# A change to a kernel

A Trainium2 kernel in Tile for eight cores. Each change is traced through the code before it is run; then its result is given, and at the end why.

## The inputs

From the reference program:

~~~python
D_MODEL = 1024
BATCH = 1
SEQ = 1024
DEPTH = 2
LRU_WIDTH = D_MODEL
LRU_BLOCKS = 8
LRU_BLOCK = LRU_WIDTH // LRU_BLOCKS
CONV_WIDTH = 4
LRU_C = 8.0
HEAD_DIM = 64
N_Q_HEADS = D_MODEL // HEAD_DIM
N_KV_HEADS = 2
GQA_GROUP = N_Q_HEADS // N_KV_HEADS
ATTN_WIDTH = N_Q_HEADS * HEAD_DIM
KV_WIDTH = N_KV_HEADS * HEAD_DIM
WINDOW = 128
REL_BUCKETS = 32
REL_MAX_DIST = 128
CHUNK = 128
GMLP_WIDTH = 2 * D_MODEL
GMLP_GROUPS = 8
GMLP_GROUP_DIM = GMLP_WIDTH // GMLP_GROUPS
EPS = 1e-6
N_EVEN = (DEPTH + 1) // 2
N_ODD = DEPTH // 2
IN_A_SPLITS = (LRU_WIDTH, LRU_WIDTH, ATTN_WIDTH, KV_WIDTH, KV_WIDTH, ATTN_WIDTH)
IN_A_WIDTH = sum(IN_A_SPLITS)
OUT_A_WIDTH = LRU_WIDTH + ATTN_WIDTH
IN_C_WIDTH = 3 * GMLP_WIDTH
kernel_name = "hybrid_rglru_swa_sink_chunked_gmlp"
~~~

The reference program's inputs, by name, type and shape, before any split over the cores:

~~~text
x: bfloat16 [1, 1024, 1024]
norm_a: bfloat16 [1, 1024]
w_in_a: bfloat16 [1, 1024, 4352]
conv_w: bfloat16 [1, 4, 1024]
conv_b: bfloat16 [1, 1024]
gate_a_w: bfloat16 [1, 8, 128, 128]
gate_a_b: bfloat16 [1, 1024]
gate_x_w: bfloat16 [1, 8, 128, 128]
gate_x_b: bfloat16 [1, 1024]
lru_lambda: bfloat16 [1, 1024]
q_norm_g: bfloat16 [1, 64]
k_norm_g: bfloat16 [1, 64]
sinks: bfloat16 [1, 16]
w_out_a: bfloat16 [1, 2048, 1024]
rel_bias: bfloat16 [32, 16]
norm_c: bfloat16 [1, 1024]
w_in_c: bfloat16 [1, 1024, 6144]
ln_v_g: bfloat16 [1, 2048]
ln_v_b: bfloat16 [1, 2048]
spatial_w: bfloat16 [1, 8, 128, 128]
spatial_b: bfloat16 [1, 8, 128]
w_out_c: bfloat16 [1, 2048, 1024]
~~~

## The kernel

This version passes the check below.

~~~python
import math
import numpy as np
import ml_dtypes
from concourse import mybir
import concourse.bass as bass
from concourse.replica_groups import get_cc_xor_peer_info
BF = mybir.dt.bfloat16
F32 = mybir.dt.float32
F16 = mybir.dt.float16
ALU = mybir.AluOpType
ACT = mybir.ActivationFunctionType
AX = mybir.AxisListType
EPS = 1e-6
GROUPS = [list(range(8))]
EIGHT = ("core_a", "core_b", "hbm")
def input_shard_spec():
    return {
        "conv_w": (None, None, EIGHT),
        "conv_b": (None, EIGHT),
        "gate_a_w": (None, EIGHT, None, None),
        "gate_a_b": (None, EIGHT),
        "gate_x_w": (None, EIGHT, None, None),
        "gate_x_b": (None, EIGHT),
        "lru_lambda": (None, EIGHT),
        "ln_v_g": (None, "hbm"),
        "ln_v_b": (None, "hbm"),
        "spatial_w": (None, "hbm", None, None),
        "spatial_b": (None, "hbm", None),
    }
def _tables():
    ident = np.eye(128, dtype=np.float32)
    anti = ident[::-1]
    causal = np.triu(np.ones((128, 128), np.float32))
    consts = np.concatenate([ident, anti, causal], 1)
    w = np.arange(384)
    dist = w - 127
    ok = (dist >= 0) & (dist < 128)
    d = np.where(ok, dist, 0)
    df = np.maximum(d, 1).astype(np.float32)
    large = 16 + (np.log(df / np.float32(16)) / np.float32(math.log(8.0)) * 16).astype(np.int32)
    bucket = np.where(d < 16, d, np.minimum(large, 31))
    hot = np.zeros((33, 384), np.float32)
    hot[bucket[ok], w[ok]] = -1.0
    hot[32, ~ok] = -1.0
    first = np.zeros((8, 1), np.float32)
    first[0] = 1e9
    return consts.astype(ml_dtypes.bfloat16), hot.astype(ml_dtypes.bfloat16), first
def kernel(tc, ins, outs):
    nc = tc.nc
    out = outs[0]
    ins = {k: v[:] for k, v in ins.items()}
    consts_np, hot_np, first_np = _tables()
    consts_d = nc.inline_tensor(consts_np, name="tab_consts")
    hot_d = nc.inline_tensor(hot_np, name="tab_hot")
    first_d = nc.inline_tensor(first_np, name="tab_first")
    V, S, T, P = nc.vector, nc.scalar, nc.tensor, nc.gpsimd
    with tc.sbuf_pool(name="per", bufs=1) as per:
        def st(shape, dt, name):
            return per.tile(shape, dt, name=name)
        stream = []
        DATA = mybir.DependencyInfo(mybir.DependencyClass.Sync, mybir.DependencyReason.DATA)
        def load(dst, src, after=None):
            i = nc.sync.dma_start(out=dst, in_=src)
            if len(stream) >= 4:
                tc.add_manual_dep(i.ins, stream[-4].ins.name, DATA, reason="throttle")
            if after is not None:
                tc.add_manual_dep(i.ins, after.ins.name, DATA, reason="behind the gather")
            stream.append(i)
        E = mybir.EngineType
        man = tc.manual_schedule(engines={E.PE, E.DVE, E.Activation, E.Pool, E.SP})
        man.__enter__()
        x_own = st([128, 1024], BF, "x_own")
        xr = ins["x"][0]
        for arm in tc.SwitchCoreId([E.SP], n=128):
            row = arm.logical % 8 * 128
            nc.sync.dma_start(out=x_own[:], in_=xr[row:row + 128, :])
        woa = [per.tile([128, 2, 1024], BF, name=f"woa{i}", tag=f"woa{i}") for i in range(8)]
        def wslot(name, i):
            return per.tile([128, 8, 512], BF, name=name, tag=f"wic{i}")
        wts = st([128, 4, 128], BF, "wts")
        brow = st([128, 4, 128], BF, "brow")
        ncg = st([128, 8], F32, "ncg")
        ident = st([128, 384], BF, "ident")
        recvL = st([128, 8, 128], BF, "recvL")
        recvA = st([128, 8, 128], BF, "recvA")
        I128 = ident[:, 0:128]
        J128 = ident[:, 128:256]
        causT = ident[:, 256:384]
        S.dma_start(out=ident[:], in_=consts_d[:])
        zero = st([128, 512], BF, "zero")
        V.memset(zero[:], 0.0)
        ready = st([128, 1], F32, "ready")
        S.activation(ready[:], zero[:, 0:1], ACT.Sqrt)
        pool_a_cm = tc.sbuf_pool(name="pa", bufs=1)
        pa = pool_a_cm.__enter__()
        ps_cm = tc.psum_pool(name="psa", bufs=1)
        ps = ps_cm.__enter__()
        def at(shape, dt, name, bufs=1, tag=None):
            return pa.tile(shape, dt, name=name, bufs=bufs, tag=tag or name)
        def bank(dt=F32):
            return ps.tile([128, 512 if dt == F32 else 1024], dt, name="s", tag="s", bufs=4)
        def wide():
            return ps.tile([128, 1024], F32, name="w", tag="w", bufs=2)
        hT = [at([128, 2, 8, 128], F16, f"hT{q}") for q in range(4)]
        kvx = at([128, 384], F16, "kvx")
        recvG = at([128, 8, 128], BF, "recvG")
        coll = tc.collective(replica_groups=GROUPS, shared_outs=[*(t[:] for t in hT), recvL[:], recvG[:], kvx[:]], sems=7, stream="a")
        cc = coll.__enter__()
        w_in = ins["w_in_a"][0].rearrange("(k p) n -> p k n", p=128)
        wkv = at([128, 8, 256], BF, "wkv")
        for q in range(2):
            load(wkv[:, q * 4:q * 4 + 4, :], w_in[:, q * 4:q * 4 + 4, 3072:3328])
        pid = nc.sync.partition_id()
        par = pid % 2
        pm = at([128, 1], F32, "pm")
        wq = [wslot("wq0", 8), wslot("wq1", 0)]
        wa = at([128, 3, 8, 128], BF, "wa")
        def load_q(n, parts, after=None):
            for q in parts:
                load(wq[n][:, 2 * q:2 * q + 2], w_in[:, 2 * q:2 * q + 2, 2048 + n * 512:2560 + n * 512], after)
        def load_a(i, off, after=None):
            load(wa[:, i], w_in[:, :, bass.ds(pid * 128 + off, 128)], after)
        load_q(0, [0, 1])
        load_a(0, 0)
        prm = at([128, 24], BF, "prm")
        nat = at([8, 128], BF, "nat")
        S.dma_start(out=nat[:], in_=ins["norm_a"][0].rearrange("(k p) -> k p", p=128))
        S.dma_start(out=prm[:, 23:24], in_=ins["lru_lambda"].rearrange("o p -> p o"))
        relb = at([33, 16], BF, "relb")
        hot = at([33, 384], BF, "hot")
        V.memset(relb[32:33, :], -1e9)
        P.dma_start(out=relb[0:32, :], in_=ins["rel_bias"])
        P.dma_start(out=hot[:], in_=hot_d[:])
        gw = at([128, 256], BF, "gw")
        gqk = at([128, 2, 64], BF, "gqk")
        P.dma_start(out=gqk[:, 0], in_=ins["q_norm_g"].broadcast_to([128, 64]))
        P.dma_start(out=gqk[:, 1], in_=ins["k_norm_g"].broadcast_to([128, 64]))
        prf = at([128, 8], F32, "prf")
        epst = st([128, 3], F32, "epst")
        V.memset(epst[:, 2:3], -0.5)
        six = st([128, 1], F32, "six")
        V.memset(six[:], 1.0 / 16)
        V.memset(epst[:, 0:1], EPS)
        V.memset(epst[:, 1:2], 64 * EPS)
        pna = bank()
        warm = wide()
        for i in range(11):
            T.matmul(warm[:, 0:512], lhsT=zero[:, 0:128], rhs=zero[:], start=True, stop=True)
            if i == 7:
                T.matmul(pna[:, 0:8], lhsT=nat[:], rhs=I128[0:8, 0:8], start=True, stop=True)
        def norm_rows(x):
            sq = at([128, 1024], BF, "sq", 1, "t2k")
            ssx = at([128, 2], F32, "ssx")
            rsx = at([128, 1], F32, "rsx")
            S.activation(sq[:, 0:512], x[:, 0:512], ACT.Square, accum_out=ssx[:, 0:1])
            V.tensor_tensor_reduce(sq[:, 512:1024], x[:, 512:1024], x[:, 512:1024], 1.0, 1024 * EPS, ALU.mult, ALU.add, ssx[:, 1:2])
            S.activation(rsx[:], ssx[:, 0:1], ACT.Sqrt, bias=ssx[:, 1:2])
            V.reciprocal(rsx[:], rsx[:])
            return rsx
        def norm_diag(rsx):
            dgx = at([128, 128], BF, "dgx")
            V.tensor_scalar(dgx[:], I128, rsx[:], None, ALU.mult)
            return dgx
        def norm_mm(x, dgx, pt, q, n):
            for k in range(n):
                kk = q * n + k
                T.matmul(pt[:, k, :], lhsT=x[:, kk * 128:(kk + 1) * 128], rhs=dgx[:], start=(k == 0), stop=(k == n - 1))
        prl = at([128, 16], F32, "prl")
        s2 = at([128, 1], F32, "s2")
        l1 = at([128, 1], F32, "l1")
        l2 = at([128, 1], F32, "l2")
        hba = at([128, 2], F32, "hba")
        gf = at([128, 64], F32, "gf")
        snkf = at([128, 16], F32, "snkf")
        dg = at([128, 4, 128], BF, "dg")
        def derive_lambda():
            V.tensor_copy(prl[:, 15:16], prm[:, 23:24])
            lam = prl[:, 15:16]
            V.tensor_scalar(l1[:], lam, -1.0, None, ALU.mult)
            V.tensor_tensor(l2[:], l1[:], lam, ALU.min)
            S.activation(l2[:], l2[:], ACT.Exp)
            S.activation(l2[:], l2[:], ACT.Ln, bias=1.0)
            S.activation(ready[:], zero[:, 0:1], ACT.Tanh)
        def derive_rates():
            V.scalar_tensor_tensor(s2[:], l1[:], 0.0, l2[:], ALU.max, ALU.add)
            V.tensor_scalar(s2[:], s2[:], -4.0, None, ALU.mult)
        def derive_conv():
            V.tensor_copy(prl[:, 8:15], prm[:, 16:23])
            V.tensor_scalar(hba[:], prl[:, 13:15], 0.5, None, ALU.mult)
            for k in range(4):
                V.tensor_scalar(dg[:, k, :], I128, prl[:, 8 + k:9 + k], None, ALU.mult)
        def derive_late():
            V.tensor_copy(prl[:, 0:8], prm[:, 8:16])
            V.tensor_scalar(snkf[:], snk[:], -1.0, None, ALU.mult)
            V.tensor_copy(ncg[:], prl[:, 0:8])
        hi_o = at([128, 8, 128], F16, "hi_o")
        vt = at([128, 2, 2, 72], F16, "vt")
        V.memset(vt[:, :, :, 64:65], 2.0)
        zaT = at([128, 3 + 1024], BF, "zaT")
        V.memset(zaT[:, 0:3], 0.0)
        rso = norm_rows(x_own)
        for i, nm in enumerate(["conv_b", "gate_a_b", "gate_x_b"]):
            S.dma_start(out=prm[:, 20 + i:21 + i], in_=ins[nm].rearrange("o p -> p o"))
        S.dma_start(out=prm[:, 16:20], in_=ins["conv_w"][0].rearrange("w p -> p w"))
        dgo = norm_diag(rso)
        V.tensor_scalar(prf[:], pna[:, 0:8], 32.0, None, ALU.mult)
        pto = [bank()[:, 0:256].rearrange("p (k t) -> p k t", k=2) for _ in range(4)]
        for q in range(4):
            norm_mm(x_own, dgo, pto[q], q, 2)
            ks = slice(2 * q, 2 * q + 2)
            last_hi = V.tensor_tensor(hi_o[:, ks, :], pto[q], prf[:, ks].unsqueeze(2).broadcast_to([128, 2, 128]), ALU.mult)
            sl = hT[q][:]
            inc = cc.remote_dma_broadcast_einops(sl, hi_o[:, ks, :], remote_sem=cc.sems[q], repeat="R p k t -> S p k R t")
            cc.wait_inc(cc.sems[q], inc, acquire=[sl])
        def queries_mm(pq, n, ks):
            for k in ks:
                T.matmul(pq, lhsT=hi_o[:, k, :], rhs=wq[n][:, k, :], start=(k == 0), stop=(k == 7))
        pf = wide()
        T.matmul(pf[0:16, 0:384], lhsT=relb[:], rhs=hot[:], start=True, stop=True)
        fb = at([16, 384], BF, "fb")
        fd = nc.dram_tensor("bias_rows", [16, 384], BF)
        i16 = at([128, 128], F16, "i16")
        V.tensor_copy(fb[:], pf[0:16, 0:384])
        V.tensor_copy(i16[:], I128)
        load_q(0, [2, 3], last_hi)
        nc.sync.dma_start(out=gw[:, 0:128], in_=ins["gate_a_w"][0, 0])
        nc.sync.dma_start(out=gw[:, 128:256], in_=ins["gate_x_w"][0, 0])
        load_a(1, 1024)
        P.dma_start(out=fd[:], in_=fb[:])
        snk = at([128, 16], BF, "snk")
        P.dma_start(out=snk[:], in_=ins["sinks"][0:1, :].broadcast_to([128, 16]))
        P.dma_start(out=prm[:, 8:16], in_=ins["norm_c"][0].rearrange("(k p) -> p k", p=128))
        wsn = at([128, 4, 128], BF, "wsn")
        nc.sync.dma_start(out=pm[:], in_=first_d[bass.ds(pid, 1), :].broadcast_to([128, 1]))
        bias = at([128, 16, 256], BF, "bias")
        fap = fd[:]
        def load_bias(q):
            load(bias[:, 4 * q:4 * q + 4], bass.AP(fap.tensor, q * 4 * 384, [[1, 128], [384, 4], [1, 256]]))
        load_bias(0)
        load_q(1, [0, 1, 2, 3])
        load_bias(1)
        load_a(2, 3328)
        load_bias(2)
        load_bias(3)
        def bias_mask(q, eng=V):
            eng.tensor_scalar(bias[:, 4 * q:4 * q + 4, 128:256], bias[:, 4 * q:4 * q + 4, 128:256], pm[:], None, ALU.add)
        w_oa = ins["w_out_a"][0].rearrange("(k p) n -> p k n", p=128)
        w_ic = ins["w_in_c"][0].rearrange("(k p) n -> p k n", p=128)
        w_oc = ins["w_out_c"][0].rearrange("(k p) n -> p k n", p=128)
        for i in range(8):
            for q in range(2):
                load(woa[i][:, q], w_oa[:, 2 * i + q])
        wic = {}
        def load_c(nm, slot, base, c):
            t = wslot(f"wc_{nm}{c}", slot)
            wic[nm, c] = t
            for q in range(4):
                load(t[:, 2 * q:2 * q + 2], w_ic[:, 2 * q:2 * q + 2, bass.ds(par * 1024 + base + c * 512, 512)])
        kT = at([128, 2, 256], F16, "kT")
        def norm_sq(src, heads):
            w = heads * 64
            sqk = at([128, 512], F32, "sqk", 1, "t2k") if heads == 8 else at([128, 128], F32, "sqk2")
            S.activation(sqk[:, 0:w], src, ACT.Square)
            return sqk
        def norm_red(sqk, heads):
            w = heads * 64
            ss = at([128, 8], F32, "ss", 2)
            V.tensor_reduce(ss[:, 0:heads], sqk[:, 0:w].rearrange("p (a b) -> p a b", a=heads), AX.X, ALU.add)
            V.tensor_scalar(ss[:, 0:heads], ss[:, 0:heads], 64 * EPS, 2.0 ** -20, ALU.add, ALU.mult)
            P.tensor_tensor(ss[:, 0:heads], ss[:, 0:heads], epst[:, 2:3].broadcast_to([128, heads]), ALU.pow)
            return ss[:, 0:heads].unsqueeze(2).broadcast_to([128, heads, 64])
        def inv_norm(src, heads):
            return norm_red(norm_sq(src, heads), heads)
        def keys_hi(hi):
            pk = bank()
            for k in range(8):
                T.matmul(pk[:, 0:256], lhsT=hi[:, k, :], rhs=wkv[:, k, :], start=(k == 0), stop=(k == 7))
            return pk
        def keys_norm(pk, slot):
            rs = inv_norm(pk[:, 0:128], 2)
            kg = at([128, 2, 64], F32, "kg")
            kvs = at([128, 384], F16, "kvs")
            kh = kvs[:, 0:256].rearrange("p (g a d) -> p g a d", g=2, a=2)
            S.copy(kvs[:, 256:384], pk[:, 128:256])
            V.tensor_tensor(kg[:], pk[:, 0:128].rearrange("p (g d) -> p g d", g=2), gf[:].unsqueeze(1).broadcast_to([128, 2, 64]), ALU.mult)
            V.tensor_tensor(kh, kg[:].unsqueeze(2).broadcast_to([128, 2, 2, 64]), rs[:, :, 0:1].unsqueeze(2).broadcast_to([128, 2, 2, 64]), ALU.mult)
            return kvs, kh
        def keys_t(khs):
            pt = bank()
            for slot, kh in enumerate(khs):
                for g in range(2):
                    T.matmul(pt[:, (g * 2 + slot) * 128:(g * 2 + slot + 1) * 128], lhsT=kh[:, g].rearrange("p a b -> p (a b)"), rhs=J128, start=True, stop=True)
            S.copy(kT[:], pt[:].rearrange("p (g t) -> p g t", g=2))
        def values_t(own, prev):
            pv = bank()
            for c, v in enumerate((own, prev)):
                T.matmul(pv[:, c * 128:(c + 1) * 128], lhsT=J128, rhs=v, start=True, stop=True)
            V.tensor_copy(vt[:, :, :, 0:64], pv[:, 0:256].rearrange("p (c g d) -> p c g d", c=2, g=2))
        qT = [at([128, 4, 128], F16, f"qT{n}") for n in range(2)]
        def queries_norm(pq, rs):
            qh = at([128, 8, 64], F16, "qh")
            V.tensor_tensor(qh[:], pq.rearrange("p (h d) -> p h d", h=8), rs, ALU.mult)
            return qh
        def queries_t(n, qh):
            pt = bank(F16)
            for h in range(4):
                T.transpose(pt[:, h * 128:(h + 1) * 128], qh[:, 2 * h:2 * h + 2].rearrange("p a b -> p (a b)"), i16[:])
            (S.copy if n else V.tensor_copy)(qT[n][:].rearrange("p h t -> p (h t)"), pt[:, 0:512])
        def scores(g):
            sc = wide()
            sv = sc[:].rearrange("p (h j) -> p h j", h=4)
            kg = g // 2
            for b in range(2):
                for h in range(2):
                    hd = 4 * g + 2 * b + h
                    half = slice(64 * h, 64 * h + 64)
                    T.matmul(sv[:, 2 * h + b, :], lhsT=qT[hd // 8][half, hd % 8 // 2, :], rhs=kT[half, kg, :], start=(b == 0), stop=(b == 1))
            return sv
        def softmax_dve(g, sv):
            mx = at([128, 4], F32, "mx", 2)
            es = at([128, 4], F32, "es", 2)
            pe = at([128, 4, 256], BF, "pe", 2)
            hs = slice(4 * g, 4 * g + 4)
            sb = at([128, 4, 256], F32, "sb0", 1, "wkv") if g % 2 == 0 else per.tile([128, 4, 256], F32, name="sb1", tag="wic7")
            for h in range(4):
                V.tensor_tensor_reduce(sb[:, h, :], sv[:, h % 2 * 2 + h // 2, :], bias[:, 4 * g + h, :], 1.0, snkf[:, 4 * g + h:4 * g + h + 1], ALU.add, ALU.min, mx[:, h:h + 1])
            return mx, es, pe, sb, hs
        def softmax_sink(t):
            mx, es, pe, sb, hs = t
            P.tensor_tensor(es[:], mx[:], snkf[:, hs], ALU.subtract)
            return t
        def softmax_exp(t, heads):
            mx, es, pe, sb, hs = t
            for h in heads:
                S.activation(pe[:, h, :], sb[:, h, :], ACT.Exp, bias=mx[:, h:h + 1], scale=-1.0)
        def softmax_end(t):
            mx, es, pe, sb, hs = t
            S.activation(es[:], es[:], ACT.Exp)
            return pe, es
        def softmax_act(t):
            softmax_exp(t, range(4))
            return softmax_end(t)
        def softmax(g, sv):
            return softmax_act(softmax_sink(softmax_dve(g, sv)))
        def probs_mm(g, pe):
            pp = bank(BF)
            for h in range(4):
                for c in range(2):
                    T.transpose(pp[:, (h * 2 + c) * 128:(h * 2 + c + 1) * 128], pe[:, h, c * 128:(c + 1) * 128], I128)
            return pp
        def probs_copy(pp, on_act):
            pT = at([128, 4, 2, 128], BF, "pT", 2)
            (S.copy if on_act else V.tensor_copy)(pT[:].rearrange("p h c q -> p (h c q)"), pp[:])
            return pT
        def probs_t(g, pe, on_act=False):
            return probs_copy(probs_mm(g, pe), on_act)
        def values(g, pT, es):
            values_out(values_mm(g, pT, es))
        def values_mm(g, pT, es):
            kg = g // 2
            po = bank()
            for h in range(4):
                for c in range(2):
                    T.matmul(po[:, h * 72:h * 72 + 65], lhsT=pT[:, h, c, :], rhs=vt[:, c, kg, 0:65], start=(c == 0), stop=(c == 1))
            pov = po[:, 0:288].rearrange("p (h d) -> p h d", h=4)
            rd = at([128, 4], F32, "rd", 2)
            return po, pov, rd, es, g
        def values_out(t):
            po, pov, rd, es, g = t
            V.scalar_tensor_tensor(rd[:], es[:], 2.0, pov[:, :, 64], ALU.mult, ALU.add)
            V.reciprocal(rd[:], rd[:])
            V.tensor_tensor(yb[:, g * 256:(g + 1) * 256].rearrange("p (h d) -> p h d", h=4), pov[:, :, 0:64], rd[:].unsqueeze(2).broadcast_to([128, 4, 64]), ALU.mult)
        xa = at([128, 1024], BF, "xa")
        sg = at([128, 1024], BF, "sg")
        ti = at([128, 1024], F32, "ti")
        aa = at([128, 1024], F32, "aa")
        a2 = at([128, 1024], F32, "a2")
        hbuf = a2
        def zmat(m, hh):
            return zpart(bank(), m, hh, range(8))
        def zpart(p, m, hh, ks):
            for k in ks:
                T.matmul(p[:], lhsT=wa[:, m, k, :], rhs=hT[k // 2][:, k % 2, hh * 4:hh * 4 + 4, :], start=(k == 0), stop=(k == 7))
            return p
        def gate_t(p):
            tg = at([128, 512], F32, "tg", 2)
            S.activation(tg[:], p[:], ACT.Tanh, scale=0.5)
            return tg
        def gate_m(p, tg, hh, dst):
            V.scalar_tensor_tensor(dst[:, hh * 512:(hh + 1) * 512], tg[:], 1.0, p[:], ALU.add, ALU.mult)
        def gate(p, hh, dst):
            gate_m(p, gate_t(p), hh, dst)
        def lru_conv(pxa, hh, ks):
            for k in ks:
                T.matmul(pxa[:], lhsT=dg[:, k, :], rhs=zaT[:, hh * 512 + k:hh * 512 + k + 512], start=(k == 0), stop=(k == 3))
        def lru_in(hh):
            pxa = bank()
            lru_conv(pxa, hh, range(4))
            lru_bias(pxa, hh)
        def lru_bias(pxa, hh):
            sl = slice(hh * 512, (hh + 1) * 512)
            if hh == 0:
                S.activation(xa[:, sl], pxa[:], ACT.Identity, bias=prl[:, 12:13])
            else:
                V.tensor_scalar(xa[:, sl], pxa[:], prl[:, 12:13], None, ALU.add)
        def lru_gates(hh):
            sl = slice(hh * 512, (hh + 1) * 512)
            pri = wide()
            pr = pri[:, 0:512]
            pi = pri[:, 512:1024]
            T.matmul(pr, lhsT=gw[:, 0:128], rhs=xa[:, sl], start=True, stop=True)
            T.matmul(pi, lhsT=gw[:, 128:256], rhs=xa[:, sl], start=True, stop=True)
            tr = aa[:, sl]
            S.activation(tr, pr, ACT.Tanh, bias=hba[:, 0:1], scale=0.5)
            S.activation(ti[:, sl], pi, ACT.Tanh, bias=hba[:, 1:2], scale=0.5)
            S.activation(tr, tr, ACT.Exp, bias=s2[:], scale=s2[:])
        def lru_input(hh):
            sl = slice(hh * 512, (hh + 1) * 512)
            V.scalar_tensor_tensor(ti[:, sl], ti[:, sl], 1.0, xa[:, sl], ALU.add, ALU.mult)
        def lru_square(hh):
            sl = slice(hh * 512, (hh + 1) * 512)
            V.tensor_tensor(a2[:, sl], aa[:, sl], aa[:, sl], ALU.mult)
        def a2a(dst, src, i):
            inc = cc.remote_dma_broadcast_einops(dst, src, remote_sem=cc.sems[i], rearrange="R p S f -> S p R f")
            cc.wait_inc(cc.sems[i], inc, acquire=[dst])
        yb = at([128, 1024], BF, "yb")
        sgb = at([128, 8, 128], BF, "sgb")
        yT = at([128, 8, 128], BF, "yT")
        yf = yT[:].rearrange("p a b -> p (a b)")
        sgbf = sgb[:].rearrange("p a b -> p (a b)")
        pk1 = keys_hi(hi_o)
        V.scalar_tensor_tensor(gf[:], gqk[:, 0], -8.0 * 2.0 ** -20, gqk[:, 1], ALU.mult, ALU.mult)
        kvs, kh1 = keys_norm(pk1, 1)
        derive_lambda()
        derive_conv()
        derive_rates()
        for arm in tc.SwitchCoreId([E.Pool], n=128):
            r = arm.logical % 8
            nxt = (r + 1) % 8
            peer = get_cc_xor_peer_info(arm.logical, r ^ nxt, node_id_4=arm.node_id_4)
            mask = 0
            for bit in [i for i in range(16) if peer.peer_dma_mask >> i & 1][:8]:
                mask |= 1 << bit
            cc.remote_dma(kvx[:], kvs[:], remote_sem=cc.sems[6], pid=peer.peer_pid, routing_id=peer.peer_routing_id, dma_engine_mask=mask)
        cc.wait_inc(cc.sems[6], 8, acquire=[kvx[:]])
        pq0 = bank()[:]
        queries_mm(pq0, 0, range(4))
        pza = wide()
        for q in range(4):
            for hh in range(2):
                for k in (2 * q, 2 * q + 1):
                    T.matmul(pza[:, hh * 512:(hh + 1) * 512], lhsT=wa[:, 0, k, :], rhs=hT[q][:, k % 2, hh * 4:hh * 4 + 4, :], start=(k == 0), stop=(k == 7))
        S.copy(zaT[:, 3:515], pza[:, 0:512])
        V.tensor_copy(zaT[:, 515:1027], pza[:, 512:1024])
        queries_mm(pq0, 0, range(4, 6))
        lru_in(0)
        queries_mm(pq0, 0, range(6, 8))
        sq0 = norm_sq(pq0, 8)
        rs0 = norm_red(sq0, 8)
        kh0 = kvx[:, 0:256].rearrange("p (g a d) -> p g a d", g=2, a=2)
        def lru_mul(hh):
            sl = slice(hh * 512, (hh + 1) * 512)
            P.tensor_tensor(ti[:, sl], a2[:, sl], ti[:, sl], ALU.mult)
        def lru_scan(hh):
            sl = slice(hh * 512, (hh + 1) * 512)
            V.tensor_tensor_scan(hbuf[:, sl], aa[:, sl], ti[:, sl], 0.0 if hh == 0 else hbuf[:, 511:512], ALU.mult, ALU.add)
        def lru_out(hh):
            sl = slice(hh * 512, (hh + 1) * 512)
            P.tensor_tensor(yf[:, sl], hbuf[:, sl], sg[:, sl], ALU.mult)
        sc = {}
        sm = {}
        pT = {}
        pxa1 = bank()
        lru_conv(pxa1, 1, range(2))
        lru_gates(0)
        lru_conv(pxa1, 1, range(2, 4))
        lru_bias(pxa1, 1)
        keys_t((kh1, kh0))
        lru_input(0)
        qh0 = queries_norm(pq0, rs0)
        bias_mask(0, P)
        pg0 = zpart(bank(), 1, 0, range(2))
        lru_gates(1)
        lru_square(0)
        P.dma_start(out=wsn[:], in_=ins["spatial_w"][0].rearrange("g t s -> t g s"))
        P.dma_start(out=brow[:].rearrange("p g t -> p (g t)"), in_=ins["spatial_b"].rearrange("o g t -> o (g t)").broadcast_to([128, 512]))
        values_t(kvs[:, 256:384], kvx[:, 256:384])
        zpart(pg0, 1, 0, range(2, 4))
        zpart(pg0, 1, 0, range(4, 6))
        queries_t(0, qh0)
        lru_square(1)
        def lru_root(hh):
            sl = slice(hh * 512, (hh + 1) * 512)
            S.activation(a2[:, sl], a2[:, sl], ACT.Sqrt, bias=six[:], scale=-1.0 / 16)
        lru_root(0)
        lru_root(1)
        S.activation(ready[:], zero[:, 0:1], ACT.Tanh)
        lru_mul(0)
        zpart(pg0, 1, 0, range(6, 8))
        pg1 = zpart(bank(), 1, 1, range(2))
        sc[0] = scores(0)
        derive_late()
        s0 = softmax_dve(0, sc[0])
        lru_input(1)
        lru_mul(1)
        sc[1] = scores(1)
        pq1 = bank()[:]
        queries_mm(pq1, 1, range(8))
        sq1_ = norm_sq(pq1, 8)
        tg0 = gate_t(pg0)
        softmax_sink(s0)
        bias_mask(1)
        zpart(pg1, 1, 1, range(2, 8))
        lru_scan(0)
        rs1 = norm_red(sq1_, 8)
        gate_m(pg0, tg0, 0, sg)
        lru_out(0)
        softmax_exp(s0, range(2))
        tg1 = gate_t(pg1)
        softmax_exp(s0, range(2, 4))
        sm[0] = softmax_end(s0)
        gate_m(pg1, tg1, 1, sg)
        lru_scan(1)
        qh1 = queries_norm(pq1, rs1)
        lru_out(1)
        a2a(recvL[:], yT[:], 4)
        pb0 = zmat(2, 0)
        tb0 = gate_t(pb0)
        bias_mask(2)
        p0 = probs_mm(0, sm[0][0])
        pT[0] = probs_copy(p0, True)
        s1 = softmax_sink(softmax_dve(1, sc[1]))
        pb1 = zpart(bank(), 2, 1, range(6))
        queries_t(1, qh1)
        zpart(pb1, 2, 1, range(6, 8))
        sc[2] = scores(2)
        bias_mask(3, P)
        v0 = values_mm(0, pT[0], sm[0][1])
        gate_m(pb0, tb0, 0, sgbf)
        tb1 = gate_t(pb1)
        sm[1] = softmax_act(s1)
        gate_m(pb1, tb1, 1, sgbf)
        s2 = softmax_sink(softmax_dve(2, sc[2]))
        a2a(recvG[:], sgb[:], 5)
        values_out(v0)
        sc[3] = scores(3)
        pacc = [bank()[:]]
        def out_a(src, ks, n):
            for k in ks:
                T.matmul(pacc[n], lhsT=src[:, k % 8, :], rhs=woa[k // 2][:, k % 2, n * 512:(n + 1) * 512], start=(k == 0), stop=(k == 15))
        pT[1] = probs_t(1, sm[1][0], True)
        out_a(recvL, range(0, 4), 0)
        s3 = softmax_dve(3, sc[3])
        sm[2] = softmax_act(s2)
        coll.__exit__(None, None, None)
        hx = [st([128, 4, 128], BF, f"hx{n}") for n in range(2)]
        rx2 = st([128, 13], F32, "rx2")
        rxr = st([128, 1], F32, "rxr")
        rx3 = st([128, 12], F32, "rx3")
        yx = [st([128, 4, 128], BF, f"yx{n}") for n in range(2)]
        gat = [st([128, 8, 256], BF, f"gat{n}") for n in range(4)]
        shared = [t[:] for t in (*hx, rx2, rxr, rx3, *yx, *gat)]
        oc_cm = tc.collective(replica_groups=GROUPS, shared_outs=shared, sems=11, stream="out")
        oc = oc_cm.__enter__()
        def swap(dst, src, sem):
            for arm in tc.SwitchCoreId([E.Pool], n=128):
                peer = get_cc_xor_peer_info(arm.logical, 1, node_id_4=arm.node_id_4)
                oc.remote_dma(dst, src, remote_sem=oc.sems[sem], pid=peer.peer_pid, routing_id=peer.peer_routing_id, dma_engine_mask=peer.peer_dma_mask)
            oc.wait_inc(oc.sems[sem], 16, acquire=[dst])
        softmax_sink(s3)
        values(1, pT[1], sm[1][1])
        sm[3] = softmax_act(s3)
        out_a(recvL, range(4, 8), 0)
        pT[2] = probs_t(2, sm[2][0])
        pacc.append(wide()[:, 0:512])
        out_a(recvL, range(0, 4), 1)
        def att_t(n):
            py = bank(BF)
            for k in range(4):
                T.transpose(py[:, k * 128:(k + 1) * 128], yb[:, (n * 4 + k) * 128:(n * 4 + k + 1) * 128], I128)
            V.tensor_tensor(recvA[:, n * 4:n * 4 + 4, :], py[:, 0:512].rearrange("p (k t) -> p k t", k=4), recvG[:, n * 4:n * 4 + 4, :], ALU.mult)
        att_t(0)
        p3 = probs_mm(3, sm[3][0])
        v2 = values_mm(2, pT[2], sm[2][1])
        pT[3] = probs_copy(p3, False)
        values_out(v2)
        out_a(recvL, range(4, 6), 1)
        pw = bank(BF)
        for g in range(4):
            T.transpose(pw[:, g * 128:(g + 1) * 128], wsn[:, g, :], I128)
        S.copy(wts[:], pw[:, 0:512].rearrange("p (g t) -> p g t", g=4))
        P.tensor_tensor(wts[:], wts[:], causT.unsqueeze(1).broadcast_to([128, 4, 128]), ALU.mult)
        values(3, pT[3], sm[3][1])
        out_a(recvA, range(8, 12), 0)
        att_t(1)
        out_a(recvL, range(6, 8), 1)
        load_c("v", 4, 2048, 0)
        load_c("v", 5, 2048, 1)
        load_c("g", 6, 4096, 0)
        load_c("u", 0, 0, 0)
        load_c("g", 8, 4096, 1)
        load_c("u", 7, 0, 1)
        pool_a_cm.__exit__(None, None, None)
        with tc.sbuf_pool(name="pc", bufs=1, reuse_waits="tile") as pc:
            def ct(shape, dt, name, bufs=1):
                return pc.tile(shape, dt, name=name, bufs=bufs)
            woc = [[ct([128, 8, 256], BF, f"woc{i}_{h}") for h in range(2)] for i in range(4)]
            lng = ct([128, 1024], BF, "lng")
            lnb = ct([128, 1024], BF, "lnb")
            P.dma_start(out=lng[:], in_=ins["ln_v_g"].broadcast_to([128, 1024]))
            P.dma_start(out=lnb[:], in_=ins["ln_v_b"].broadcast_to([128, 1024]))
            for h in range(2):
                first_k = (par if h == 0 else (pid + 1) % 2) * 8
                for i in range(4):
                    for q in range(2):
                        load(woc[i][h][:, 4 * q:4 * q + 4], w_oc[:, bass.ds(first_k + 4 * q, 4), i * 256:(i + 1) * 256])
            x1 = ct([128, 1024], F32, "x1")
            x1b = ct([128, 1024], BF, "x1b")
            sq1 = ct([128, 512], BF, "sq1")
            ss1 = ct([128, 2], F32, "ss1")
            hc = [ct([128, 4, 128], BF, f"hc{n}") for n in range(2)]
            def residual_b(n):
                sl = slice(n * 512, (n + 1) * 512)
                V.tensor_tensor(x1b[:, sl], pacc[n], x_own[:, sl], ALU.add)
                S.activation(sq1[:], x1b[:, sl], ACT.Square, accum_out=ss1[:, n:n + 1])
            def residual_f(n):
                sl = slice(n * 512, (n + 1) * 512)
                V.tensor_tensor(x1[:, sl], pacc[n], x_own[:, sl], ALU.add)
            def norm_c_t(n):
                ptx = bank(BF)
                for k in range(4):
                    T.transpose(ptx[:, k * 128:(k + 1) * 128], x1b[:, (n * 4 + k) * 128:(n * 4 + k + 1) * 128], I128)
                V.tensor_tensor(hc[n][:], ptx[:, 0:512].rearrange("p (k t) -> p k t", k=4), ncg[:, 4 * n:4 * n + 4].unsqueeze(2).broadcast_to([128, 4, 128]), ALU.mult)
                swap(hx[n][:], hc[n][:], n)
            def zmm(p, h, nm, c, ks):
                for k in ks:
                    T.matmul(p, lhsT=h[k // 4][:, k % 4, :], rhs=wic[nm, c][:, k, :], start=(k == 0), stop=(k == 7))
            out_a(recvA, range(12, 16), 0)
            residual_b(0)
            out_a(recvA, range(8, 12), 1)
            norm_c_t(0)
            out_a(recvA, range(12, 16), 1)
            residual_b(1)
            pvo = [bank(), bank()]
            for c in range(2):
                zmm(pvo[c][:], hc, "v", c, range(0, 4))
                if c == 0:
                    norm_c_t(1)
            m2 = ct([128, 13], F32, "m2")
            m3 = ct([128, 12], F32, "m3")
            rvb = ct([128, 2], F32, "rvb")
            V.tensor_tensor(m2[:, 12:13], ss1[:, 0:1], ss1[:, 1:2], ALU.add)
            V.tensor_scalar(m2[:, 12:13], m2[:, 12:13], 1.0 / 1024, EPS, ALU.mult, ALU.add)
            V.tensor_copy(rvb[:, 0:1], m2[:, 12:13])
            hr = ct([128, 2], F32, "hr")
            hrb = ct([128, 2, 2], BF, "hrb")
            rrow = ct([128, 128], F32, "rrow")
            P.tensor_tensor(hr[:, 0:1], rvb[:, 0:1], epst[:, 2:3], ALU.pow)
            swap(rxr[:], hr[:, 0:1], 10)
            residual_f(0)
            residual_f(1)
            for c in range(2):
                zmm(pvo[c][:], hc, "v", c, range(4, 8))
                V.bn_stats(m2[:, 6 * c:6 * c + 6], pvo[c][:])
            swap(rx2[:], m2[:], 2)
            V.tensor_copy(hr[:, 1:2], rxr[:])
            V.tensor_copy(hrb[:, 0], hr[:])
            V.tensor_tensor(hrb[:, 1], hr[:], hrb[:, 0], ALU.subtract)
            prow = bank()
            hcs = [ct([128, 4, 128], BF, f"hcs{n}") for n in range(2)]
            hxs = [ct([128, 4, 128], BF, f"hxs{n}") for n in range(2)]
            for r in range(2):
                for i in range(2):
                    T.matmul(prow[:, r * 128:(r + 1) * 128], lhsT=hrb[:, i, r:r + 1].broadcast_to([128, 128]), rhs=I128, start=(i == 0), stop=(i == 1))
            S.copy(rrow[:], prow[:, 0:128])
            for n in range(2):
                V.tensor_tensor(hxs[n][:], hx[n][:], prow[:, 128:256].unsqueeze(1).broadcast_to([128, 4, 128]), ALU.mult)
                P.tensor_tensor(hcs[n][:], hc[n][:], rrow[:].unsqueeze(1).broadcast_to([128, 4, 128]), ALU.mult)
            pvx = [bank(), bank()]
            for c in range(2):
                zmm(pvx[c][:], hx, "v", c, range(8))
                V.bn_stats(m3[:, 6 * c:6 * c + 6], pvx[c][:])
            swap(rx3[:], m3[:], 3)
            vn = [[ct([128, 512], BF, f"vn{r}{c}") for c in range(2)] for r in range(2)]
            def spatial_stats(r, mine, theirs):
                ag = ct([128, 24], F32, f"ag{r}")
                mv = ct([128, 2], F32, f"mv{r}")
                c1 = ct([128, 1], F32, f"c1{r}")
                c0 = ct([128, 1], F32, f"c0{r}")
                V.tensor_copy(ag[:, 0:12], mine[:, 0:12])
                V.tensor_copy(ag[:, 12:24], theirs[:, 0:12])
                V.bn_aggr(mv[:], ag[:])
                V.scalar_tensor_tensor(c1[:], rvb[:, r:r + 1], EPS, mv[:, 1:2], ALU.mult, ALU.add)
                P.tensor_tensor(c1[:], c1[:], epst[:, 2:3], ALU.pow)
                V.scalar_tensor_tensor(c0[:], mv[:, 0:1], -1.0, c1[:], ALU.mult, ALU.mult)
                return c0, c1
            def spatial_norm(r, st_, pv, engs):
                c0, c1 = st_
                for c in range(2):
                    S.activation(vn[r][c][:], pv[c][:], ACT.Identity, bias=c0[:], scale=c1[:])
                for c in range(2):
                    sl = slice(c * 512, (c + 1) * 512)
                    engs[c].tensor_tensor(vn[r][c][:], vn[r][c][:], lng[:, sl], ALU.mult)
                    engs[c].tensor_tensor(vn[r][c][:], vn[r][c][:], lnb[:, sl], ALU.add)
            V.tensor_copy(rvb[:, 1:2], rx2[:, 12:13])
            spatial_norm(1, spatial_stats(1, m3, rx2), pvx, (V, V))
            own_stats = spatial_stats(0, m2, rx3)
            yT2 = [[ct([128, 4, 128], BF, f"yT{r}{c}") for c in range(2)] for r in range(2)]
            def spatial(r, c):
                psg = bank()[:]
                for j in range(4):
                    T.matmul(psg[:, j * 128:(j + 1) * 128], lhsT=vn[r][c][:, j * 128:(j + 1) * 128], rhs=wts[:, 2 * c + j // 2, :], start=(j == 0), stop=(j == 3))
                return psg
            def gate_c(r, c, tgc, pg):
                V.scalar_tensor_tensor(tgc[:], tgc[:], 1.0, pg, ALU.add, ALU.mult)
            def gate_s(c, psg, tgc, bc):
                b4 = bc[:].rearrange("p (g a t) -> p g a t", g=2, a=2)
                V.tensor_tensor(b4, psg.rearrange("p (g a t) -> p g a t", g=2, a=2), brow[:, 2 * c:2 * c + 2].unsqueeze(2).broadcast_to([128, 2, 2, 128]), ALU.add)
                V.tensor_tensor(bc[:], bc[:], tgc[:], ALU.mult)
            def gmm(p, hs, nm, c, ks):
                for k in ks:
                    for j in range(4):
                        T.matmul(p[:, j * 128:(j + 1) * 128], lhsT=wic[nm, c][:, k, j * 128:(j + 1) * 128], rhs=hs[k // 4][:, k % 4, :], start=(k == 0 and j == 0), stop=(k == 7 and j == 3))
            def gated(r, c):
                tgc = ct([128, 512], F32, "tgc", 2)
                bc = ct([128, 512], F32, "bc", 2)
                hs = hxs if r else hcs
                if r:
                    wgu = wide()
                    pg, pu = wgu[:, 0:512], wgu[:, 512:1024]
                else:
                    pg, pu = bank()[:], wide()[:, 0:512]
                gmm(pg, hs, "g", c, range(8))
                S.activation(tgc[:], pg, ACT.Tanh, scale=0.5)
                if r:
                    gmm(pu, hs, "u", c, range(8))
                    psg = spatial(r, c)
                    gate_c(r, c, tgc, pg)
                    gate_s(c, psg, tgc, bc)
                else:
                    gate_c(r, c, tgc, pg)
                    gmm(pu, hs, "u", c, range(4))
                    psg = spatial(r, c)
                    gate_s(c, psg, tgc, bc)
                    gmm(pu, hs, "u", c, range(4, 8))
                V.scalar_tensor_tensor(yT2[r][c][:].rearrange("p k t -> p (k t)"), pu, 0.5, bc[:], ALU.mult, ALU.mult)
                if r:
                    swap(yx[c][:], yT2[r][c][:], 4 + c)
            gated(1, 0)
            spatial_norm(0, own_stats, pvo, (V, P))
            gated(1, 1)
            gated(0, 0)
            gated(0, 1)
            ob = ct([128, 1024], BF, "ob")
            ov = out[0].rearrange("(r p) n -> p r n", p=128)
            pieces = [(i * 256, i * 256 + 256) for i in range(4)]
            acc = [wide(), bank(), bank(), wide()]
            def out_c(n, ys, half, ks):
                for k in ks:
                    T.matmul(acc[n][:, 0:256], lhsT=ys[k // 4][:, k % 4, :], rhs=woc[n][half][:, k, :], start=(half == 0 and k == 0), stop=(half == 0 and k == 7))
            for n in range(2):
                out_c(n, yT2[0], 0, range(4))
                out_c(n, yx, 1, range(8))
            for n, (a, b) in enumerate(pieces):
                if n >= 2:
                    out_c(n, yT2[0], 0, range(4))
                    out_c(n, yx, 1, range(8))
                out_c(n, yT2[0], 0, range(4, 8))
                V.tensor_tensor(ob[:, a:b], acc[n][:, 0:256], x1[:, a:b], ALU.add)
            for arm in tc.SwitchCoreId([E.Pool, E.SP], n=128):
                rank = arm.logical % 8
                if rank:
                    peer = get_cc_xor_peer_info(arm.logical, rank, node_id_4=arm.node_id_4)
                    for n, (a, b) in enumerate(pieces):
                        oc.remote_dma(gat[n][:, rank, :], ob[:, a:b], remote_sem=oc.sems[6 + n], pid=peer.peer_pid, routing_id=peer.peer_routing_id, dma_engine_mask=peer.peer_dma_mask)
                else:
                    total = sum(bin(get_cc_xor_peer_info(arm.logical + r, r, node_id_4=arm.node_id_4).peer_dma_mask).count("1") for r in range(1, 8))
                    for n, (a, b) in enumerate(pieces):
                        oc.wait_inc(oc.sems[6 + n], total, acquire=[gat[n][:]])
                        nc.sync.dma_start(out=ov[:, 0, a:b], in_=ob[:, a:b])
                        nc.sync.dma_start(out=ov[:, 1:8, a:b], in_=gat[n][:, 1:8, :])
            oc_cm.__exit__(None, None, None)
        man.__exit__(None, None, None)
        ps_cm.__exit__(None, None, None)
~~~

## The check

Each version is built for the chip and then run in the instruction-level simulator with its race detector on. The run must end, and the outputs must be finite and agree with the reference within bounds. A version can fail by a data race, a semaphore race, a deadlock, NaN or inf, wrong values, a read of memory that it has not written, or a refusal by the build. The simulator fills memory that was never written with NaN and refuses most reads of bytes that still belong to an earlier tile. Tile gives a tile its slot at its first write; tiles of one tag take their slots in the order in which the code first writes them, while other ready work may be reordered; a deadlock over slots is found when the kernel is built.

## Change 1, to the kernel above

~~~diff
--- before.py
+++ after.py
@@ -663,23 +663,28 @@
                 zmm(pvo[c][:], hc, "v", c, range(4, 8))
                 V.bn_stats(m2[:, 6 * c:6 * c + 6], pvo[c][:])
             swap(rx2[:], m2[:], 2)
-            V.tensor_copy(hr[:, 1:2], rxr[:])
-            V.tensor_copy(hrb[:, 0], hr[:])
-            V.tensor_tensor(hrb[:, 1], hr[:], hrb[:, 0], ALU.subtract)
-            prow = bank()
+            prow = wide()
             hcs = [ct([128, 4, 128], BF, f"hcs{n}") for n in range(2)]
             hxs = [ct([128, 4, 128], BF, f"hxs{n}") for n in range(2)]
-            for r in range(2):
+            def root_row(r):
+                V.tensor_copy(hrb[:, r, 0:1], hr[:, r:r + 1])
+                V.tensor_tensor(hrb[:, r, 1:2], hr[:, r:r + 1], hrb[:, r, 0:1], ALU.subtract)
                 for i in range(2):
-                    T.matmul(prow[:, r * 128:(r + 1) * 128], lhsT=hrb[:, i, r:r + 1].broadcast_to([128, 128]), rhs=I128, start=(i == 0), stop=(i == 1))
+                    T.matmul(prow[:, r * 128:(r + 1) * 128], lhsT=hrb[:, r, i:i + 1].broadcast_to([128, 128]), rhs=I128, start=(i == 0), stop=(i == 1))
+            root_row(0)
             S.copy(rrow[:], prow[:, 0:128])
             for n in range(2):
-                V.tensor_tensor(hxs[n][:], hx[n][:], prow[:, 128:256].unsqueeze(1).broadcast_to([128, 4, 128]), ALU.mult)
                 P.tensor_tensor(hcs[n][:], hc[n][:], rrow[:].unsqueeze(1).broadcast_to([128, 4, 128]), ALU.mult)
             pvx = [bank(), bank()]
-            for c in range(2):
-                zmm(pvx[c][:], hx, "v", c, range(8))
-                V.bn_stats(m3[:, 6 * c:6 * c + 6], pvx[c][:])
+            zmm(pvx[0][:], hx, "v", 0, range(8))
+            V.bn_stats(m3[:, 0:6], pvx[0][:])
+            zmm(pvx[1][:], hx, "v", 1, range(3))
+            V.tensor_copy(hr[:, 1:2], rxr[:])
+            root_row(1)
+            for n in range(2):
+                V.tensor_tensor(hxs[n][:], hx[n][:], prow[:, 128:256].unsqueeze(1).broadcast_to([128, 4, 128]), ALU.mult)
+            zmm(pvx[1][:], hx, "v", 1, range(3, 8))
+            V.bn_stats(m3[:, 6:12], pvx[1][:])
             swap(rx3[:], m3[:], 3)
             vn = [[ct([128, 512], BF, f"vn{r}{c}") for c in range(2)] for r in range(2)]
             def spatial_stats(r, mine, theirs):
@@ -731,9 +736,10 @@
                 else:
                     pg, pu = bank()[:], wide()[:, 0:512]
                 gmm(pg, hs, "g", c, range(8))
+                if r:
+                    gmm(pu, hs, "u", c, range(8))
                 S.activation(tgc[:], pg, ACT.Tanh, scale=0.5)
                 if r:
-                    gmm(pu, hs, "u", c, range(8))
                     psg = spatial(r, c)
                     gate_c(r, c, tgc, pg)
                     gate_s(c, psg, tgc, bc)
~~~

### Trace

**Step 1. Hunks.**
- `prow` moves from `bank()` (tag `s`, 4 slots of one bank) to `wide()` (tag `w`, 2 slots of two banks).
- `root_row(r)` replaces the joint split and matmul loop; `hrb` is now indexed `[:, r, i]` instead of `[:, i, r]`.
- Row 0 is built, copied to `rrow` and used for `hcs` before `rxr` is read.
- The copy of `rxr` into `hr[:, 1:2]`, row 1 and both `hxs` writes move between k=2 and k=3 of `pvx[1]`.
- The `pvx` loop is unrolled, with `m3` columns 0:6 and 6:12.
- In `gated(1, c)`, the `pu` matmuls are issued before the Tanh on `pg`.

**Step 2. `hrb` indices.** `hrb` is [128, 2, 2] bf16. For r=0, `V.tensor_copy(hrb[:, r, 0:1], hr[:, r:r + 1])` writes element 0, and the subtract writes element 1 from `hr[:, 0:1]` and element 0. The matmuls read `hrb[:, 0, 0:1]` and `hrb[:, 0, 1:2]`, both just written. For r=1 they are elements 2 and 3. High part plus remainder goes through `rhs=I128` for each row, the same sum as before with the two inner axes exchanged. Offsets are whole bf16 elements, and the 128-wide stationary operand is a broadcast of one column, the same form as before. Values agree.

**Step 3. Is `hr` written before each read?** `hr[:, 0:1]` comes from `P.tensor_tensor(hr[:, 0:1], rvb[:, 0:1], ...)`, printed above the hunk. Row 0 no longer reads `hr[:, 1:2]`; the old whole-tile copy did. `hr[:, 1:2]` is written by `V.tensor_copy(hr[:, 1:2], rxr[:])` immediately before `root_row(1)`. The swap out of `hr[:, 0:1]` reads bytes 0 to 3 of the row, while the new write covers bytes 4 to 7. There is no overlap.

**Step 4. Does the late read of `rxr` still stand behind its arrival?** `swap(rxr[:], hr[:, 0:1], 10)` ends in `oc.wait_inc(oc.sems[10], 16, acquire=[dst])`. That call stays where it was, ahead of the moved read. The read is the first access to `rxr` after the acquire, so the dependency attaches to it wherever it stands. Semaphore 10 has one use, and no wait is dropped. The sends on semaphores 10, 2 and 3 keep their order.

**Step 5. Wide slots.** First writes near the end run `sc[2]`, `sc[3]`, `pacc[1]`, `prow`, then `wgu` for (1,0) and (1,1), `pu` for (0,0) and (0,1), `acc[0]`, `acc[3]`. `pacc[1]` needs the slot of `sc[2]`, last read in `softmax_dve(2, ...)`. `prow` needs that of `sc[3]`, last read in `softmax_dve(3, sc[3])`, long before. At `root_row(0)`, `pacc[1]` and `prow` are the two live tiles. The first `wgu` needs one of them gone: `pacc[1]` is last read by `residual_f(1)`, issued on VectorE before the hunk. The second needs `prow` gone: its last readers are the `hxs` multiplies, issued before `swap(rx3...)`. After that come `pu`(0,0), `pu`(0,1), `acc[0]` and `acc[3]`, each behind the `yT2` write of the tile two places earlier, or behind the output add where `acc` is involved. `acc[3]`'s first write follows the last read of `pu`(0,1). Nothing waits on a later instruction.

**Step 6. One-bank slots.** At the hunk `pacc[0]` is finished by `residual_f(0)`, and the transposes of `norm_c_t(1)` are read by the `hc[1]` multiply. `pvo[0]` and `pvo[1]` stay live until `spatial_norm(0, ...)`. `pvx[0]` and `pvx[1]` take the two freed slots: four of four. The next tile is `psg` in `gated(1, 0)`, after `spatial_norm(1, ...)` has issued the last reads of both `pvx`. Demand is one less than before at the peak, so no cycle appears.

**Step 7. Accumulation in `pvx[1]` and `prow`.** `zmm(pvx[1][:], hx, "v", 1, range(3))` sets start at k=0 only; `range(3, 8)` sets stop at k=7. Between them `root_row(1)` writes the first bank of `prow`, whose i=0 matmul has start. The Trainium skill's PSUM page limits that clear to the whole bank holding the output and the quadrants written. `prow` and `pvx[1]` are separate live tiles in separate banks, so the bits for k=0..2 survive. In `prow` the clear also covers row 0, but only bits go, and row 0's group had ended at i=1. Its data was consumed by `S.copy(rrow[:], prow[:, 0:128])`.

**Step 8. Could row 1's matmul meet that ScalarE copy in one bank?** Columns 0:128 and 128:256 occupy bytes 0 to 1023 of the same 2 KiB bank, and PSUM collisions go by bank and quadrant. Both accesses belong to one tile, and same-bank accesses by two engines within a tensor are serialized. The copy is issued first, so the matmul waits for it. The copy depends only on row 0, so this wait ends. The `hxs` reads by VectorE follow row 1 the same way.

**Step 9. Queue order around the insertion.** PE: row 0, `pvx[0]` k 0..7, `pvx[1]` k 0..2, row 1, k 3..7. VectorE: row 0 split, `bn_stats` of `pvx[0]`, copy of `rxr`, row 1 split, two `hxs`, `bn_stats` of `pvx[1]`. Row 1 on PE needs VectorE past `bn_stats(m3[:, 0:6])`, which needs only `pvx[0]`, earlier on PE. The second `bn_stats` needs k=7, behind row 1, which needs the split ahead of it and the `rrow` copy on ScalarE. ScalarE and GpSimd need row 0 alone for `rrow` and `hcs`. The partner's `rxr` send stands before all this in each core's Pool code. The graph is acyclic.

**Step 10. New operand forms.** `hxs` has one PSUM input and one SBUF input. GpSimd multiplies `hc` by `rrow`, both SBUF. `m3[:, 0:6]` and `m3[:, 6:12]` match the old `6 * c` slices, and both are written before `swap(rx3[:], m3[:], 3)`. `hcs` and `hxs` are written before `gmm` uses them.

**Step 11. Tanh after `pu`.** In r=1, `pg` is columns 0:512 of `wgu` and `pu` is 512:1024, two different banks. `pu`'s start clears only its own bank, so `pg` is intact when `S.activation(tgc[:], pg, ...)` reads it. `tgc` is still written before `gate_c`. PE order is unchanged, and the `pu` matmuls never depend on `tgc`. The r=0 branch is untouched.

**Step 12. Forecast.** No fault was reached. The riskiest new access is row 1's matmul into the bank that ScalarE reads for `rrow`; it is closed by both touching the single tile from `prow = wide()`, with the copy issued first. The expected result is a pass with the same values.

Verdict before the run: it passes the check (chance of passing: 92 in 100).

### Result

The version passed the check.

## Why change 1 passed

A near version deadlocked:

~~~text
concourse.bass_interp.DeadlockException: Deadlock detected!
Tile s_1640 (needed by I-1650, InstMatmult from kernel.py::637) is waiting for a slot of tag 's' (without tag= or offset=, a tile's tag is its name) of pool 'psa' (bufs=4); all of that tag's slots are held by s_1199, s_1200, s_1627, s_1639.
If the tiles on a line above must be live at the same time, raise bufs= for their tag or give some of them another tag.
Core 0, ins I-1651, InstMatmult from kernel.py::637 deadlocked waiting for instruction I-1650, InstMatmult from kernel.py::637 to start in instruction I-1651
[cut]
~~~

From that version to this one:

~~~diff
--- before.py
+++ after.py
@@ -664,5 +664,5 @@
                 V.bn_stats(m2[:, 6 * c:6 * c + 6], pvo[c][:])
             swap(rx2[:], m2[:], 2)
-            prow = bank()
+            prow = wide()
             hcs = [ct([128, 4, 128], BF, f"hcs{n}") for n in range(2)]
             hxs = [ct([128, 4, 128], BF, f"hxs{n}") for n in range(2)]
~~~

The easiest place to break was the count of `bank()` slots: tag `s` has `bufs=4`. At this hunk `pvo[0]` and `pvo[1]` stay live until `spatial_norm(0, own_stats, pvo, (V, P))`, and `pvx = [bank(), bank()]` takes the other two.

The moved block makes `prow` live longer. Its last readers, the `hxs` multiplies, need `root_row(1)`, whose matmuls stand on the PE queue behind `zmm(pvx[1][:], hx, "v", 1, range(3))`.

With `prow = bank()` the near version therefore needs five `s` slots at once. Its message fits: s_1640 needed by I-1650, a matmul, while s_1199, s_1200, s_1627 and s_1639 hold all four. Likely s_1640 is `pvx[1]`, and the holders are the two `pvo`, `prow` and `pvx[0]`; the message does not give these names. `pvx[1]` cannot start until `prow` is released, and `prow` cannot be released until matmuls behind it have run.

`prow = wide()` moves the tile to tag `w`, which has two slots. The tile before it there, `pacc[1]`, ends at `residual_f(1)`, issued on VectorE ahead of row 0's split, so it is finished before `prow` is first written.

In the earlier passing kernel `prow` was also a `bank()`, but all its readers were issued before `pvx` was written. The rule comes from the message and the code's `bufs=4`.

On a chip. No chip run of this version is shown, and a pass in the simulator leaves that open.

The trace in hindsight. Right cause. Step 6 decided it by counting four of four `s` tiles, with step 5 showing that both `w` slots are released in time; the near version's message confirms the count.

Step 5 has a false clause: "or behind the output add where `acc` is involved". No wide tile it lists needs an output add. `acc[0]` can take the slot of `pu`(0,0) and `acc[3]` that of `pu`(0,1), both released by `yT2` writes; the add on `acc[0]` itself follows matmuls that need `yT2[0][1]`. Step 5 also calls `pacc[1]` live at `root_row(0)`, but its last read, `residual_f(1)`, stands on VectorE ahead of the split that row 0's matmuls need. Step 6's "one less than before at the peak" is false as well: the earlier kernel also peaked at four `s` tiles, because `pvx[1]` could take the slot that `prow` had left.

Step 12 named the bank shared by the `rrow` copy and row 1 as the riskiest point; the run shows the slot choice was the place that breaks. The pass settles the index, write-before-read and queue doubts of steps 2, 3 and 9 in the simulator only.

To carry over. When a tile's last reads are moved behind the first matmul of a later tile of the same tag, count the live tiles of that tag against `bufs`, and check whether the later tile can start before the earlier one is released.
